# A change to a kernel

A Trainium2 kernel in raw Bass. Each change is traced through the code before it is run; then its result is given, and at the end why.

## The inputs

From the reference program:

~~~python
D_MODEL = 1024
BATCH = 1
SEQ = 1024
DEPTH = 1
DEC_BATCH = 8
DEC_SEQ = 1
PAST_LEN = 8192
PAGE_SIZE = 128
MIX_WIDTH = D_MODEL
SB_WIDTH = MIX_WIDTH // 2
SSM_WIDTH = MIX_WIDTH - SB_WIDTH
SB_HEAD_DIM = 64
SB_HEADS = SB_WIDTH // SB_HEAD_DIM
SB_BIAS_INIT = -8.0
SSM_GROUP = 16
SSM_GROUPS = SSM_WIDTH // SSM_GROUP
SSM_STATE = 64
D_FF = 2816
N_MEM = 256
X_HEADS = 4
X_HEAD_DIM = D_MODEL // X_HEADS
Q_BLOCK = 128
EPS = 1e-6
DT_MIN = 0.001
DT_MAX = 0.1
A_RE_CLIP = -1e-4
kernel_name = 'hymba_stickbreak_s5_macaron_step'
F32 = jnp.float32
~~~

The reference program's inputs, by name, type and shape:

~~~text
x_prompt: float32 [1, 1024, 1024]
x_sample: float32 [8, 1, 1024]
cache_k: float32 [1, 640, 128, 8, 64]
cache_v: float32 [1, 640, 128, 8, 64]
state_ssm_re: float32 [1, 8, 32, 64]
state_ssm_im: float32 [1, 8, 32, 64]
cache_mem_k: float32 [1, 8, 256, 4, 256]
cache_mem_v: float32 [1, 8, 256, 4, 256]
page_table: int32 [8, 64]
mem_prompt: float32 [1, 256, 1024]
g_ffn1: float32 [1, 1024]
w_ffn1_gate: float32 [1, 1024, 2816]
w_ffn1_up: float32 [1, 1024, 2816]
w_ffn1_down: float32 [1, 2816, 1024]
g_mix: float32 [1, 1024]
w_in: float32 [1, 1024, 2048]
sb_bias: float32 [1, 8]
ssm_a_re: float32 [1, 32, 64]
ssm_a_im: float32 [1, 32, 64]
ssm_log_dt: float32 [1, 32]
ssm_b_re: float32 [1, 32, 64, 16]
ssm_b_im: float32 [1, 32, 64, 16]
ssm_c_re: float32 [1, 32, 16, 64]
ssm_c_im: float32 [1, 32, 16, 64]
ssm_d: float32 [1, 512]
w_glu: float32 [1, 512, 512]
b_glu: float32 [1, 512]
g_sb_out: float32 [1, 512]
g_ssm_out: float32 [1, 512]
w_out: float32 [1, 1024, 1024]
g_xattn: float32 [1, 1024]
g_mem: float32 [1, 1024]
w_xq: float32 [1, 1024, 1024]
w_xk: float32 [1, 1024, 1024]
w_xv: float32 [1, 1024, 1024]
w_xo: float32 [1, 1024, 1024]
g_ffn2: float32 [1, 1024]
w_ffn2_gate: float32 [1, 1024, 2816]
w_ffn2_up: float32 [1, 1024, 2816]
w_ffn2_down: float32 [1, 2816, 1024]
g_final: float32 [1024]
~~~

## The kernel

This version passes the check below. Parts that the changes do not touch are left out, as marked.

~~~python
import math
from contextlib import ExitStack
import concourse.bass as bass
from concourse import mybir
from concourse.alu_op_type import AluOpType as ALU
F32 = mybir.dt.float32
F32R = mybir.dt.float32r
I32 = mybir.dt.int32
ACT = mybir.ActivationFunctionType
AX = mybir.AxisListType
ds = bass.ds
P = 128
EPS = 1e-6
KD = 8
NP = 1024
NS = 8
NT = NP + NS
D = 1024
FF = 2816
# ... lines 20 to 26 left out
class Stream:
# ... lines 28 to 32 left out
    def credits_dve(self, dve):
        dve.sem_inc(self.lo_done, RAW_RING)
    def load(self, eng, n, c, src, shape=None):
        eng.wait_ge(self.lo_done, n + 1)
        dst = self.k.raw[:, c % RAW_RING, 0:self.width]
        if shape:
            dst = dst.rearrange("p (k m) -> p k m", k=shape)
        eng.dma_start(dst, src).then_inc(self.landed[c % RAW_RING], 16)
    def hi(self, act, n, c, turn, free=None, used=None):
# ... lines 42 to 44 left out
        act.activation(self.k.whi[c % W_RING][:, 0:self.width], self.k.raw[:, c % RAW_RING, 0:self.width], ACT.Copy).then_inc(self.hi_done, 1)
    def lo(self, dve, n, c):
        dve.wait_ge(self.hi_done, n + 1)
        dve.tensor_tensor(self.k.wlo[c % W_RING][:, 0:self.width], self.k.raw[:, c % RAW_RING, 0:self.width],
                          self.k.whi[c % W_RING][:, 0:self.width].bitcast(F32), ALU.subtract).then_inc(self.lo_done, 1)
    def ready(self, pe, n):
        pe.wait_ge(self.lo_done, n + 1 + RAW_RING)
def each_unit(eng, count, body):
    full = count // 6
    if full > 1:
        with eng.Fori(0, full) as i:
            for c in range(6):
                body(i * 6 + c, c, i * 3 + (c // 2 + 1))
    elif full:
# ... lines 59 to 62 left out
def three_passes(pe, out, whi, wlo, rhi, rlo, first, last):
    pe.matmul(out, whi, rhi, start=first, stop=False)
    pe.matmul(out, whi, rlo, start=False, stop=False)
    return pe.matmul(out, wlo, rhi, start=False, stop=last)
class Norm:
# ... lines 68 to 73 left out
    def act(self, act):
# ... lines 75 to 84 left out
        for t in range(len(self.tiles) + 1):
# ... lines 86 to 98 left out
            elif self.lo is not None:
# ... lines 100 to 108 left out
    def dve(self, v):
# ... lines 110 to 117 left out
        for m in range(total):
            t, k = divmod(m, B)
# ... lines 120 to 143 left out
class Late:
# ... lines 145 to 149 left out
    def at(self, m):
        t, k = divmod(m, KD)
# ... lines 152 to 207 left out
class Project:
    def __init__(self, k, name, count, src, hi, lo, tiles, banks, blocks=KD, late=None):
# ... lines 210 to 213 left out
        self.drained = k.sem(f"{name}_drained")
        assert 6 * len(tiles) % len(banks) == 0 and (count < 12 or count % 6 >= 3)
    def bank(self, c, t):
        return self.banks[(c * len(self.tiles) + t) % len(self.banks)]
    def units(self, eng, body):
# ... lines 219 to 221 left out
        else:
            each_unit(eng, self.count, body)
    def sp(self, sp):
        self.units(sp, lambda n, c, turn: self.w.load(sp, n, c, self.src(n, c, turn - 1), self.blocks))
    def credits_dve(self, v):
        self.w.credits_dve(v)
    def credits_drain(self, eng):
        eng.sem_inc(self.drained, len(self.banks))
    def act(self, act, drain=None, ahead=True):
        T = len(self.tiles)
        def hi(n, c, turn):
            self.w.hi(act, n, c, turn, self.summed, n * T + T)
        def step(n, c, turn):
            self.half = turn - 1
            if drain:
                for t, (t0, size) in enumerate(self.tiles):
                    act.wait_ge(self.summed, n * T + (t + 1 + W_RING * T))
                    drain(n, c, t, t0, size, self.bank(c, t))
# ... lines 240 to 270 left out
    def dve(self, v, drain=None, ahead=True):
        T = len(self.tiles)
        def step(n, c, turn):
            if drain:
                for t, (t0, size) in enumerate(self.tiles):
# ... lines 276 to 278 left out
                    drain(n, c, t, t0, size, self.bank(c, t))
# ... lines 280 to 284 left out
    def pe(self, pe):
        T = len(self.tiles)
        pe.sem_inc(self.summed, W_RING * T)
        def step(n, c, turn):
            self.w.ready(pe, n)
            for t, (t0, size) in enumerate(self.tiles):
                pe.wait_ge(self.drained, n * T + (t + 1))
                for k in range(self.blocks):
                    if self.late and n == 0:
                        self.late.operand(pe, t, k)
                    i = three_passes(pe, self.k.ps[self.bank(c, t)][:, 0:size],
                                     self.k.whi[c % 3][:, k * P:(k + 1) * P], self.k.wlo[c % 3][:, k * P:(k + 1) * P],
                                     self.hi_[:, k, t0:t0 + size], self.lo_[:, k, t0:t0 + size], k == 0,
                                     k == self.blocks - 1)
                i.then_inc(self.summed, 1)
                if self.late and n == 1:
                    self.late.sums(pe, t)
        self.units(pe, step)
class Timetable:
    PER_GROUP = 12
    TICKS = 132
    PERIOD = 15
    CHUNKS = 32
    QUADS = 16
    V_TICKS = 13
    WEIGHED_HERE = 6
# ... lines 311 to 319 stand in the diff
    def quads(self, t):
        b, at = divmod(t - self.VALUES - (self.PERIOD - 1), self.PERIOD)
        if not (0 <= b < self.WEIGHED_HERE and at < self.V_TICKS):
            return range(0)
        return range(b * self.QUADS + at * self.QUADS // self.V_TICKS,
                     b * self.QUADS + (at + 1) * self.QUADS // self.V_TICKS)
    def weighed(self, t, after):
        b = self.sample(t, after)
        return None if b is None or b >= self.WEIGHED_HERE else b
    def quads_before(self, t):
        return sum(len(self.quads(x)) for x in range(t))
class Decode:
    PAGES = 64
    KC = 2
    KR = 4
    VR = 8
    def __init__(self, k, name):
        self.k, a = k, k.a
        self.keys = a["cache_k"].rearrange("g p n -> p g n")
        self.values = a["cache_v"].rearrange("g p n -> p g n")
        self.kt = k.at(f"{name}_kt", [P, self.KR, self.KC * 512])
        self.vt = k.at(f"{name}_vt", [P, self.VR, 512])
        self.q = k.at(f"{name}_q", [P, 512])
# ... lines 343 to 351 left out
        self.pages = k.at(f"{name}_pages", [1, NS * self.PAGES], I32)
# ... lines 353 to 356 left out
        self.v_in = [k.sem(f"{name}_v_in{r}") for r in range(self.VR)]
# ... lines 358 to 367 left out
        self.v_used = k.sem(f"{name}_v_used")
# ... lines 369 to 371 left out
    def load_tables(self, sp):
        sp.dma_start(self.pages[:, :], self.k.a["page_table"].rearrange("b g -> (b g)").rearrange("(a n) -> a n", a=1)).then_inc(self.tables_in, 16)
        sp.dma_start(self.bias[:, :], self.k.a["sb_bias"].rearrange("(a n) -> a n", a=1).to_broadcast([P, NS])).then_inc(self.tables_in, 16)
        sp.wait_ge(self.tables_in, 32)
    def load_k(self, sp, n):
        b, c = divmod(n, 32)
# ... lines 378 to 383 left out
        for j in range(self.KC):
            at = b * self.PAGES + c * self.KC + j
            page = sp.value_load(self.pages[0:1, at:at + 1], min_val=0, max_val=639)
            sp.dma_start(self.kt[:, n % self.KR, j * 512:(j + 1) * 512], self.keys[:, ds(page, 1), :]).then_inc(self.k_in[n % self.KR], 16)
# ... lines 388 to 403 left out
    def load_v(self, pool, n):
        if n >= self.VR:
            pool.wait_ge(self.v_used, n // 4 - self.VR // 4 + 1)
        page = pool.value_load(self.pages[0:1, n:n + 1], min_val=0, max_val=639)
        pool.dma_start(self.vt[:, n % self.VR], self.values[:, ds(page, 1), :]).then_inc(self.v_in[n % self.VR], 16)
    def score(self, v, n):
        b, c = divmod(n, 32)
# ... lines 411 to 440 left out
        last = 8 * (self.PAGES - 1)
# ... lines 442 to 452 left out
    def own_heads(self, v, b):
        v.wait_ge(self.v_used, (b + 1) * 16)
# ... lines 455 to 468 left out
    def weights(self, act, b):
# ... lines 470 to 473 left out
        elif b:
            act.wait_ge(self.v_used, b * 16)
# ... lines 476 to 493 left out
    def weigh(self, pe, n):
        b, quad = divmod(n, 16)
        if quad == 0:
# ... lines 497 to 499 left out
        for c in range(4):
            p = n * 4 + c
            pe.wait_ge(self.v_in[p % self.VR], (p // self.VR + 1) * 16)
            i = pe.matmul(self.k.ps[6][32 * c:32 * c + 32, :], self.w[:, quad * 32:(quad + 1) * 32], self.vt[:, p % self.VR],
                          start=quad == 0, stop=quad == 15)
        i.then_inc(self.v_used, 1)
# ... lines 506 to 511 left out
class Values:
    VR = 8
    FIRST = Timetable.WEIGHED_HERE
    COUNT = NS - FIRST
    BANKS = (6, 7)
    def __init__(self, k, vt, w, own, mask, pages):
        self.k, self.vt, self.w, self.own, self.mask, self.pages = k, vt, w, own, mask, pages
        self.values = k.a["cache_v"].rearrange("g p n -> p g n")
        self.pages_in, self.weights_in, self.consts, self.v_used, self.own_done, self.columns_done, self.stored = (
            k.sem(f"late_v_{s}") for s in ("pages_in", "weights_in", "consts", "used", "own_done", "columns", "stored"))
        self.v_in = [k.sem(f"late_v_in{r}") for r in range(self.VR)]
    def load_pages(self, sp):
        sp.dma_start(self.pages[:, :], self.k.a["page_table"][self.FIRST:NS].rearrange("b g -> (b g)").rearrange("(a n) -> a n", a=1)).then_inc(self.pages_in, 16)
    def load_weights(self, sp):
        sp.wait_ge(self.k.weights_kept, 16 * self.COUNT)
        for b in range(self.COUNT):
            sp.dma_start(self.w[:, b], self.k.ws_dram[b]).then_inc(self.weights_in, 16)
    def prepare(self, pool):
        pool.memset(self.mask[:, :], 1.0).then_inc(self.consts, 1)
        for c in range(4):
            rows = self.mask[32 * c:32 * c + 32, :]
            pool.wait_ge(self.consts, 1 + 2 * c)
            pool.affine_select(out=rows, in_=rows, compare_op=ALU.is_ge, fill=0.0, base=512 * c,
                               pattern=[[1, 512]], channel_multiplier=-64).then_inc(self.consts, 1)
            pool.wait_ge(self.consts, 2 + 2 * c)
# ... lines 537 to 547 stand in the diff
            pe.wait_ge(self.weights_in, 16 * self.COUNT)
        for c in range(4):
            p = n * 4 + c
            pe.wait_ge(self.v_in[p % self.VR], (p // self.VR + 1) * 16)
            i = pe.matmul(self.k.ps[self.BANKS[b]][32 * c:32 * c + 32, :], self.w[:, b, quad * 32:(quad + 1) * 32],
                          self.vt[:, p % self.VR], start=quad == 0, stop=quad == 15)
        i.then_inc(self.v_used, 1)
    def own_heads(self, v, b):
        v.wait_ge(self.consts, 9)
        v.wait_ge(self.v_used, (b + 1) * 16)
        v.tensor_tensor(self.own[:, b], self.k.ps[self.BANKS[b]], self.mask[:, :], ALU.mult).then_inc(self.own_done, 1)
    def columns(self, pe, b):
        pe.wait_ge(self.own_done, b + 1)
        for j in range(4):
            i = pe.matmul(self.k.ps[self.BANKS[b]][:, j:j + 1], self.own[:, b, j * P:(j + 1) * P], self.k.ones[:, 0:1],
                          start=True, stop=True)
        i.then_inc(self.columns_done, 1)
    def store(self, act, b):
        act.wait_ge(self.columns_done, b + 1)
        act.activation(self.k.osT[:, :, self.FIRST + b:self.FIRST + b + 1],
                       self.k.ps[self.BANKS[b]][:, 0:4].rearrange("p (k a) -> p k a", a=1), ACT.Copy).then_inc(self.stored, 1)
class Kernel:
    def __init__(self, nc, a, o):
# ... lines 571 to 576 left out
    def at(self, name, shape, dt=F32):
# ... lines 578 to 583 left out
    def persistent(self):
# ... lines 585 to 588 left out
        self.whi = [self.at(f"whi{s}", [P, D], F32R) for s in range(W_RING)]
# ... lines 590 to 597 left out
        self.ps = [self.psum[:, b * 512:(b + 1) * 512] for b in range(8)]
# ... lines 599 to 611 left out
    def samples_ahead(self):
        nc, a, o, ps, place = self.nc, self.a, self.o, self.ps, self.place
        CH, RING, NFF, FB = 256, 5, FF // 256, FF // P
        T, L, C, G = 16, 8, 16, 32
# ... lines 616 to 667 left out
        order = [("rows", 0)]
# ... lines 669 to 676 left out
        at = {item: n for n, item in enumerate(order)}
        bank_of = lambda item: ps[5 + at[item] % 2]
        groups_of = lambda i: slice(i // 2 * 8 + i % 2, i // 2 * 8 + 8, 2)
        names = ("consts", "x_in", "rows_in", "dt_in", "b_in", "c_in", "d_in", "used", "x_ps", "x_sb", "squared", "sums", "rooted",
                 "inverse", "h", "acc_sb", "pre_ps", "silu", "g", "turned", "taken", "v", "act", "kg_added", "delta", "moved",
# ... lines 682 to 690 left out
        with nc.Block() as block:
# ... lines 692 to 746 left out
            def _(act):
# ... lines 748 to 768 left out
                def silu(c):
                    act.wait_ge(q["pre_ps"], c + 1)
                    act.activation(sg[:, c], small(c)[:, 0:2 * NS], ACT.Silu)
                    act.activation(up[:, c], small(c)[:, 2 * NS:4 * NS], ACT.Copy).then_inc(q["silu"], 1)
# ... lines 773 to 795 left out
                for c in range(NFF):
# ... lines 797 to 800 left out
                    if c:
                        silu(c - 1)
# ... lines 803 to 811 left out
                silu(NFF - 1)
# ... lines 813 to 816 left out
                def hi(m):
                    t, k = divmod(m, KD)
# ... lines 819 to 843 left out
            def _(v):
# ... lines 845 to 985 left out
                v.wait_ge(q["silu"], NFF)
# ... lines 987 to 1033 left out
            def _(pe):
# ... lines 1035 to 1052 left out
                def pre(c):
                    pe.wait_ge(q["acc_sb"], c + 1)
                    if c >= 2:
                        pe.wait_ge(q["silu"], c - 1)
# ... lines 1057 to 1137 left out
                def out_rows(b):
# ... lines 1139 to 1141 left out
                    elif b >= 2:
                        pe.wait_ge(q["rows_sb"], b - 1)
                    mm(ps[5 + b % 2][0:NS, :], sel[:, :], ac[:, b], start=True, stop=True).then_inc(q["rows_ps"], 1)
                for c in range(8):
                    n = IN0 + c
                    if c == 4:
                        pe.wait_ge(q["p_scaled"], 2 * KD)
                    pe.wait_ge(landed[n % RING], 16 * (n // RING + 1))
                    for k in range(KD):
                        r = 32 * (k % 4)
                        i = mm(ps[BANKS_IN[c // 2]][r:r + 32, c % 2 * CH:(c % 2 + 1) * CH], hT[:, 1, k], wide_view(n)[:, k], start=k < 4, stop=k >= 4)
                    i.then_inc(q["used"], 1)
                    if c % 2 and c > 1:
                        out_rows(c // 2 - 1)
                out_rows(3)
    def ffn1(self):
        nc, a, ps = self.nc, self.a, self.ps
        self.cursor = self.arena
        name, tiles, gate, up, down = "ffn", PROMPT_TILES, a["w_ffn1_gate"], a["w_ffn1_up"], a["w_ffn1_down"]
        T, N, GROUPS, DOWNS, DR = 2, NP, FF // 256, 2 * KD, 2
        plan = Timetable()
        hhi, hlo = self.hhi, self.hlo
        self.cursor += 2 * 4 * KD * N
        ghi = self.at(f"{name}_ghi", [P, 2, N], F32R)
# ... lines 1166 to 1172 stand in the diff
        up_ps = self.sem(f"{name}_up_ps")
        silu = self.sem(f"{name}_silu")
        g_done = self.sem(f"{name}_g_done")
        g_hi = self.sem(f"{name}_g_hi")
        g_lo = self.sem(f"{name}_g_lo")
        down_ps = self.sem(f"{name}_down_ps")
        drained = self.sem(f"{name}_drained")
        def weight_unit(n):
            i, c = divmod(n, 6)
            if c < 4:
                return (gate, up)[c % 2].rearrange("(k p) n -> p k n", p=P)[:, :, i * 256 + c // 2 * P:i * 256 + (c // 2 + 1) * P], 8
            return down.rearrange("(b p) n -> p b n", p=P)[:, i * 2 + c - 4:i * 2 + c - 3, :], 1
        def split_in(t):
            i, at = divmod(t, plan.PER_GROUP)
            if at == 0:
                return [i * 6 + 1, i * 6 + 2] if i else [2]
            n = {2: 3, 4: 4, 6: 5, 8: 6}.get(at)
            return [] if n is None or i * 6 + n >= GROUPS * 6 else [i * 6 + n]
        ticks = range(plan.TICKS)
        with nc.Block() as block:
            @block.sync
            def _(sp):
                def load(n):
                    if n < GROUPS * 6:
                        src, parts = weight_unit(n)
                        w.load(sp, n, n % 6, src, parts)
                d.load_tables(sp)
                for n in range(4):
                    load(n)
                for n in range(d.KR):
                    d.load_k(sp, n)
                for t in ticks:
                    for n in split_in(t):
                        load(n + RAW_RING)
                    for n in plan.chunks(t):
                        if n + d.KR < NS * plan.CHUNKS:
                            d.load_k(sp, n + d.KR)
            @block.gpsimd
            def _(pool):
                d.prepare(pool)
                begun = 0
                for t in ticks:
                    until = min(4 * plan.quads_before(t) + d.VR, plan.WEIGHED_HERE * d.PAGES)
                    for n in range(begun, until if t >= plan.PERIOD + 2 else 0):
# ... lines 1217 to 1219 left out
            def _(act):
                act.sem_inc(silu, T)
# ... lines 1222 to 1226 left out
                def silu_tile(i, f, t):
                    act.wait_ge(gate_ps, i * (2 * T) + (f * T + t + 1))
                    act.wait_ge(g_done, i * (2 * T) + (f * T + t + 1))
                    act.activation(sg[:, t], ps[GATE[t]], ACT.Silu).then_inc(silu, 1)
                def g_hi_tile(i, f, t):
                    act.wait_ge(g_done, i * (2 * T) + (f * T + t + 1 + T))
                    act.wait_ge(down_ps, i * DOWNS + 1)
# ... lines 1234 to 1241 left out
                for t in ticks:
                    i, at = divmod(t, plan.PER_GROUP)
                    base = i * (2 * T)
                    if at == 0:
                        if i:
                            hi(i * 6 + 1, down_ps, i * DOWNS + 1)
                        hi(i * 6 + 2, down_ps, i * DOWNS + 1)
                    elif at == 1:
                        silu_tile(i, 0, 0)
                    elif at == 2:
                        silu_tile(i, 0, 1)
                        hi(i * 6 + 3, gate_ps, base + T)
                    elif at == 3:
                        g_hi_tile(i, 0, 0)
                    elif at == 4:
                        g_hi_tile(i, 0, 1)
                        hi(i * 6 + 4, up_ps, base + T)
                    elif at == 5:
                        silu_tile(i, 1, 0)
                    elif at == 6:
                        silu_tile(i, 1, 1)
                        hi(i * 6 + 5, gate_ps, base + 2 * T)
                    elif at == 7:
                        g_hi_tile(i, 1, 0)
                    elif at == 8:
                        hi(i * 6 + 6, up_ps, base + 2 * T)
                        g_hi_tile(i, 1, 1)
                    beside(t)
                for t in range(plan.TICKS, plan.TICKS + plan.PERIOD):
                    beside(t)
                act.wait_ge(self.weights_kept, 16 * (NS - plan.WEIGHED_HERE))
            @block.vector
            def _(v):
# ... lines 1275 to 1281 stand in the diff
                    v.wait_ge(up_ps, i * (2 * T) + (f * T + t + 1))
                    v.wait_ge(silu, i * (2 * T) + (f * T + t + 1 + T))
                    v.wait_ge(g_lo, i * (2 * T) + (f * T + t + 1))
                    v.tensor_tensor(gt[:, t], sg[:, t], ps[UP[t]], ALU.mult).then_inc(g_done, 1)
                def g_lo_tile(i, f, t):
                    v.wait_ge(g_hi, i * (2 * T) + (f * T + t + 1))
                    part = slice(t * 512, (t + 1) * 512)
                    v.tensor_tensor(glo[:, f, part], gt[:, t], ghi[:, f, part].bitcast(F32), ALU.subtract).then_inc(g_lo, 1)
                def beside(t):
                    if (b := plan.sample(t, plan.SOFT)) is not None:
                        d.softplus(v, b)
                    if (b := plan.sample(t, plan.LATER)) is not None:
                        d.later_pages(v, b)
                    if (b := plan.sample(t, plan.LOGW)) is not None:
                        d.log_weights(v, b)
                    if (b := plan.weighed(t, plan.OWN)) is not None:
                        d.own_heads(v, b)
                def drain(i, m):
# ... lines 1300 to 1306 stand in the diff
                    chunks = iter(plan.chunks(t))
                    tiles_down = iter(range(4 * (at - 8), 4 * (at - 7)) if at >= 8 else ())
                    def drain_next():
                        m = next(tiles_down, None)
                        if m is not None:
                            drain(i, m)
                    def score_next():
                        n = next(chunks, None)
                        if n is not None:
                            d.score(v, n)
                            drain_next()
                            d.score_heads(v, n)
                            drain_next()
                    if at in (3, 4):
                        g_tile(i, 0, at - 3)
                    elif at in (7, 8):
                        g_tile(i, 1, at - 7)
                    for n in split_in(t):
                        w.lo(v, n, n % 6)
                    beside(t)
                    score_next()
                    if at in (4, 5):
                        g_lo_tile(i, 0, at - 4)
                    elif at in (7, 8):
                        g_lo_tile(i, 1, at - 7)
                    score_next()
                    score_next()
                    for m in tiles_down:
                        drain(i, m)
                    if (b := plan.sample(t, 0)) is not None:
                        d.add_bias(v, b)
                for t in range(plan.TICKS, plan.TICKS + plan.PERIOD):
                    beside(t)
            @block.tensor
            def _(pe):
                pe.sem_inc(down_ps, 1)
                def unit_tile(i, c, t):
                    f, is_up = divmod(c, 2)
                    if t == 0:
# ... lines 1346 to 1351 stand in the diff
                                            hlo[:, k, t * 512:(t + 1) * 512], k == 0, k == KD - 1)
                    last.then_inc(up_ps if is_up else gate_ps, 1)
                def down_tile(i, m):
                    t, k = divmod(m, KD)
                    if m == 0:
                        w.ready(pe, i * 6 + 4)
# ... lines 1358 to 1366 stand in the diff
                def beside(t):
                    for n in plan.quads(t):
                        d.weigh(pe, n)
                    if (b := plan.weighed(t, plan.COLUMNS)) is not None:
                        d.columns(pe, b)
                    if (b := plan.sample(t, plan.SUMS)) is not None:
                        d.page_sums(pe, b)
                    if (b := plan.sample(t, plan.TRI)) is not None:
                        d.within_page(pe, b)
                for t in ticks:
                    i, at = divmod(t, plan.PER_GROUP)
                    if at < 8:
                        unit_tile(i, at // 2, at % 2)
                    else:
                        for m in range(4 * (at - 8), 4 * (at - 7)):
                            down_tile(i, m)
                    beside(t)
                for t in range(plan.TICKS, plan.TICKS + plan.PERIOD):
                    beside(t)
    def ffn(self, name, tiles, gate, up, down, gain):
        nc, a, ps = self.nc, self.a, self.ps
        self.cursor = self.arena
        T = len(tiles)
        N = tiles[-1][0] + tiles[-1][1]
        GROUPS = FF // 256
# ... lines 1392 to 1399 left out
        DR = 2
        GATE = list(range(T))
        UP = list(range(T, 2 * T))
        DOWN = [2 * T, 2 * T + 1]
# ... lines 1404 to 1409 left out
        late = Late(self, f"{name}_n", tiles, lambda k, t0, n: self.xT[:, k, t0:t0 + n],
                    lambda k: self.gains[:, gain, k:k + 1], hhi, hlo, square, acc, root, mean, DOWN)
# ... lines 1412 to 1415 left out
        silu = self.sem(f"{name}_silu")
        g_done = self.sem(f"{name}_g_done")
# ... lines 1418 to 1420 left out
        drained = self.sem(f"{name}_drained")
        added = self.sem(f"{name}_added")
        def gate_unit(wt, i, f):
            return wt.rearrange("(k p) n -> p k n", p=P)[:, :, ds(i * 256 + f * P, P)]
        def down_unit(i, f):
            return down.rearrange("(b p) n -> p b n", p=P)[:, ds(i * 2 + f, 1), :]
        def groups(eng, body):
            body(0, False)
            with eng.Fori(1, GROUPS - 1) as i:
                body(i, False)
            body(GROUPS - 1, True)
        with nc.Block() as block:
            @block.sync
            def _(sp):
                def body(i, last):
                    def unit(c, j, e):
                        if j is None or isinstance(j, int) and j > GROUPS - 1:
                            return
                        if c < 4:
                            w.load(sp, j * 6 + c, c, gate_unit((gate, up)[c % 2], j, c // 2), 8)
                        else:
                            w.load(sp, j * 6 + c, c, down_unit(j, c - 4), 1)
# ... lines 1443 to 1447 left out
                for c in range(4):
                    w.load(sp, c, c, gate_unit((gate, up)[c % 2], 0, c // 2), 8)
                groups(sp, body)
            @block.gpsimd
            def _(pool):
                pool.sem_inc(added, DR)
                def body(i, last):
                    for m in range(TILES_DOWN):
                        t, k = divmod(m, KD)
                        t0, n = tiles[t]
                        x = self.xT[:, k, t0:t0 + n]
                        pool.wait_ge(drained, i * TILES_DOWN + (m + 3))
                        pool.tensor_tensor(x, x, dt_[:, m % DR, 0:n], ALU.add).then_inc(added, 1)
                groups(pool, body)
            @block.scalar
            def _(act):
                act.sem_inc(silu, T)
                act.sem_inc(drained, 2)
# ... lines 1466 to 1474 left out
                def silus(i, f):
                    for t, (t0, n) in enumerate(tiles):
                        act.wait_ge(gate_r, i * (2 * T) + (f * T + t + 1 + T))
                        act.wait_ge(g_done, i * (2 * T) + (f * T + t + 1))
                        act.activation(sg[:, t, 0:n], gr[:, t, 0:n], ACT.Silu).then_inc(silu, 1)
                def g_his(i, f):
                    for t, (t0, n) in enumerate(tiles):
                        act.wait_ge(g_done, i * (2 * T) + (f * T + t + 1 + T))
                        act.wait_ge(down_ps, i * TILES_DOWN + 1)
                        act.activation(ghi[:, f, t0:t0 + n], gt[:, t, 0:n], ACT.Copy).then_inc(g_hi, 1)
                def body(i, last):
# ... lines 1486 to 1496 left out
                    for m in range(TILES_DOWN):
# ... lines 1498 to 1500 left out
                        act.activation(dt_[:, m % DR, 0:n], ps[DOWN[m % 2]][:, 0:n], ACT.Copy,
                                       scale=0.5).then_inc(drained, 1)
# ... lines 1503 to 1506 left out
            def _(v):
                w.credits_dve(v)
                v.sem_inc(g_done, T)
                v.sem_inc(g_lo, T)
                v.sem_inc(gate_r, T)
                v.sem_inc(up_r, T)
# ... lines 1513 to 1519 left out
                def gates(i, f):
                    for t, (t0, n) in enumerate(tiles):
# ... lines 1522 to 1524 left out
                        v.wait_ge(silu, i * (2 * T) + (f * T + t + 1))
                        v.tensor_tensor(gr[:, t, 0:n], ps[GATE[t]][:, 0:n], late.inverse_rms(t), ALU.mult).then_inc(gate_r, 1)
                def gs(i, f):
                    for t, (t0, n) in enumerate(tiles):
                        v.wait_ge(up_ps, i * (2 * T) + (f * T + t + 1))
                        v.wait_ge(g_lo, i * (2 * T) + (f * T + t + 1))
                        v.tensor_tensor(gt[:, t, 0:n], ps[UP[t]][:, 0:n], late.inverse_rms(t), ALU.mult).then_inc(up_r, 1)
                    for t, (t0, n) in enumerate(tiles):
                        v.wait_ge(silu, i * (2 * T) + (f * T + t + 1 + T))
                        v.wait_ge(up_r, i * (2 * T) + (f * T + t + 1 + T))
                        v.tensor_tensor(gt[:, t, 0:n], gt[:, t, 0:n], sg[:, t, 0:n], ALU.mult).then_inc(g_done, 1)
# ... lines 1536 to 1554 left out
            def _(pe):
                pe.sem_inc(down_ps, 1)
                def unit(i, c):
                    f, is_up = divmod(c, 2)
                    w.ready(pe, i * 6 + c)
                    for t, (t0, n) in enumerate(tiles):
                        pe.wait_ge(up_r if is_up else gate_r, i * (2 * T) + (f * T + t + 1))
                        bank = (UP if is_up else GATE)[t]
                        for k in range(KD):
                            if isinstance(i, int) and i == 0 and c == 0:
                                late.operand(pe, t, k)
                            last = three_passes(pe, ps[bank][:, 0:n], self.whi[c % 3][:, k * P:(k + 1) * P],
# ... lines 1567 to 1571 left out
                def body(i, last):
# ... lines 1573 to 1576 left out
                    for m in range(TILES_DOWN):
                        t, k = divmod(m, KD)
# ... lines 1579 to 1581 left out
                        pe.wait_ge(drained, i * TILES_DOWN + (m + 1))
                        for f in range(2):
                            j = three_passes(pe, ps[DOWN[m % 2]][:, 0:n], self.whi[1 + f][:, k * P:(k + 1) * P],
# ... lines 1585 to 1588 left out
    def project_in(self):
# ... lines 1590 to 1600 left out
        proj = Project(self, "in", 16, lambda n, c, half: a["w_in"].rearrange("(k p) n -> p k n", p=P)[:, :, ds(n * P, P)],
                       hhi, hlo, PROMPT_TILES, [0, 1, 2, 3, 4, 5], late=late)
        with nc.Block() as block:
# ... lines 1604 to 1610 left out
            def _(v):
                proj.credits_dve(v)
                proj.credits_drain(v)
                def drain(n, c, t, t0, size, bank):
                    v.tensor_tensor(self.qkvu[:, n, t0:t0 + size], self.ps[bank][:, 0:size], late.inverse_rms(t),
                                    ALU.mult).then_inc(proj.drained, 1)
# ... lines 1617 to 1620 left out
    def attention(self):
        nc, a, o, ps = self.nc, self.a, self.o, self.ps
# ... lines 1623 to 1640 left out
        S = {n: self.sem(f"at_{n}") for n in names}
# ... lines 1642 to 1658 left out
        with nc.Block() as block:
# ... lines 1660 to 1749 left out
            def _(pe):
# ... lines 1751 to 1766 left out
                def turn(item):
                    n = number[item]
                    if n >= 2:
                        before = items[n - 2]
                        if before[0] == "rows":
                            pe.wait_ge(S["v_rows" if before[2] else "k_rows"], before[1] * 2 + before[3] + 1)
                        else:
                            pe.wait_ge(S["taken"], sum(x[0] == "turn" for x in items[:n - 1]))
# ... lines 1775 to 1787 left out
                def values(s):
# ... lines 1789 to 1793 left out
                    pe.wait_ge(S["taken"], sum(x[0] == "turn" for x in items[:number[of_step(s)[-1]] + 1]))
# ... lines 1795 to 1802 left out
                for i in range(STEPS + 3):
# ... lines 1804 to 1812 left out
                    if i >= 3:
                        values(i - 3)
    def ssm(self):
        nc, a, o, ps = self.nc, self.a, self.o, self.ps
        T, L, C, G = 16, 8, 16, 32
# ... lines 1818 to 1835 left out
        S = [place("s_S0", [P, T, SW], 33), place("s_S1", [P, T, SW], 21, ring=True)]
# ... lines 1837 to 1842 left out
        late_v = Values(self, place("s_vt", [P, Values.VR, 512], 99), place("s_vw", [P, Values.COUNT, 512], 41.25),
                        place("s_vown", [P, Values.COUNT, 512], 56), place("s_vmask", [P, 512], 29.25, ring=True),
                        place("s_vpages", [1, Values.COUNT * 64], 80.125, I32))
        glu = Project(self, "glu", 4, lambda n, c, half: a["w_glu"].rearrange("(k p) n -> p k n", p=P)[:, :, n * P:(n + 1) * P],
                      ghi, glo, ALL_TILES, [0, 1, 2, 3, 4, 5], blocks=4)
        names = ("gm_in", "rot_in", "ck_in", "smalls_in", "u_in", "toep_in", "cleared", "quad", "taken", "v", "ystores", "split_hi",
                 "split_lo", "gated")
        q = {n: self.sem(f"s_{n}") for n in names}
        groups_of = lambda i: slice(i // 2 * 8 + i % 2, i // 2 * 8 + 8, 2)
        quads, kinds = 0, {}
        for kind, n in (("U", 8), ("X", 11), ("gsum", 16), ("final", 1), ("y", 8), ("ysample", 8), ("turn", 9)):
            kinds[kind] = quads
            quads += n
        with nc.Block() as block:
            @block.sync
            def _(sp):
                late_v.load_pages(sp)
                sp.wait_ge(q["cleared"], 1)
                sp.dma_start(Us[0:NS, :, 0], self.us_dram.rearrange("b (g c) -> b g c", c=C)).then_inc(q["u_in"], 16)
                sp.dma_start(Us[32:32 + NS, :, L - 1], self.us_dram.rearrange("b (g c) -> b g c", c=C)).then_inc(q["u_in"], 16)
                for i in range(2):
                    sp.dma_start(gm[i][:, :, :].rearrange("p t n -> p (t n)"), self.gm_dram[i]).then_inc(q["gm_in"], 16)
                for i in range(2):
                    sp.dma_start(rot[i][:, :, :].rearrange("p t n -> p (t n)"), self.rot_dram[i]).then_inc(q["rot_in"], 16)
                sp.dma_start(smalls[:, :], self.smalls_dram).then_inc(q["smalls_in"], 16)
                for i in range(2):
                    sp.dma_start(ck[i][:, :, :, :].rearrange("p t k c -> p (t k c)"), self.ck_dram[i]).then_inc(q["ck_in"], 16)
                sp.wait_ge(q["cleared"], 2)
                taps = self.kg_dram.rearrange("c (g n) -> c g n", g=G)
                for l in range(L):
# ... lines 1873 to 1878 stand in the diff
                for j, dst in enumerate(("ssm_re_sample", "ssm_im_sample")):
                    sp.dma_start(o[dst].rearrange("b (t x) -> (b t) x", x=P), srows[:, 2 + j]).then_inc(q["ystores"], 16)
                sp.wait_ge(q["taken"], kinds["turn"])
                glu.sp(sp)
                sp.wait_ge(q["ystores"], 64)
            @block.gpsimd
            def _(pool):
                pool.memset(Us[:, :, :], 0.0).then_inc(q["cleared"], 1)
# ... lines 1887 to 1894 stand in the diff
                def take(kind, i, out, in_, func=ACT.Copy, last=True, **kw):
                    act.wait_ge(q["quad"], kinds[kind] + i + 1)
                    ins = act.activation(out, in_, func, **kw)
                    if last:
                        ins.then_inc(q["taken"], 1)
                def bank(kind, i):
                    return ps[(kinds[kind] + i) % 4]
                for i in range(8):
                    take("U", i, U[:, :, i], bank("U", i).rearrange("p (g c) -> p g c", c=C))
                for i in range(11):
                    n = min(3, G - 3 * i)
                    take("X", i, X[:, 3 * i:3 * i + n].rearrange("p g n -> p (g n)"), bank("X", i)[:, 0:n * XW])
                for i in range(16):
                    b = bank("gsum", i)[:, 0:2 * XW].rearrange("p (i n) -> p i n", i=2)
                    for j in range(2):
                        take("gsum", i, S[j][:, i, 1:SW], b[:, j, 0:P], last=False)
                    take("gsum", i, gsm[:, :, i], b[:, :, XW - NS:XW])
                take("final", 0, srows[0:T, 0:2].rearrange("p i x -> p (i x)"), bank("final", 0)[0:T, 0:2 * P], last=False)
                take("final", 0, srows[:, 2:4].rearrange("p i x -> p (i x)"), bank("final", 0)[:, 2 * P:4 * P])
                for i in range(8):
                    take("y", i, yg[:, :, :].rearrange("p l (g c) -> p g l c", c=C)[:, groups_of(i)],
                         bank("y", i).rearrange("p (g l c) -> p g l c", g=4, l=L), ACT.Gelu_apprx_tanh)
                for i in range(8):
                    take("ysample", i, ys[:, :].rearrange("p (g c) -> p g c", c=C)[:, groups_of(i)],
                         bank("ysample", i)[0:NS].rearrange("p (g n) -> p g n", g=4)[:, :, 0:C], ACT.Gelu_apprx_tanh)
                for b in range(Values.COUNT):
                    late_v.store(act, b)
                for i in range(8):
                    take("turn", i, gT[:, :, i:NP:L], bank("turn", i).rearrange("p (k n) -> p k n", k=4))
                take("turn", 8, gT[:, :, NP:NT], bank("turn", 8)[:, 0:4 * NS].rearrange("p (k n) -> p k n", k=4))
                act.wait_ge(q["taken"], kinds["turn"] + 9)
# ... lines 1926 to 1928 left out
                def gate(n, c, tt, t0, size, bank_):
# ... lines 1930 to 1932 left out
                    act.activation(sig[:, m % 2, 0:size], ps[bank_][:, 0:size], ACT.Sigmoid,
                                   bias=self.b_glu[:, n:n + 1]).then_inc(glu.drained, 1)
                glu.act(act, gate, ahead=False)
            @block.vector
            def _(v):
# ... lines 1938 to 1960 left out
                v.wait_ge(q["taken"], kinds["gsum"] + 16)
# ... lines 1962 to 1986 left out
                for b in range(Values.COUNT):
                    late_v.own_heads(v, b)
# ... lines 1989 to 1991 left out
                def gated(n, c, tt_, t0, size, bank_):
                    m = n * 3 + tt_
                    v.wait_ge(glu.drained, 6 + m + 1)
# ... lines 1995 to 1998 left out
            def _(pe):
                def quad(kind, i):
                    n = kinds[kind] + i
# ... lines 2002 to 2004 left out
                def done(ins):
                    ins.then_inc(q["quad"], 1)
                mm, turn = pe.matmul, pe.transpose
                for l in range(8):
                    b = quad("U", l)
# ... lines 2010 to 2012 left out
                pe.wait_ge(q["taken"], kinds["X"])
                pe.wait_ge(q["u_in"], 32)
                for i in range(11):
                    b = quad("X", i)
# ... lines 2017 to 2021 left out
                pe.wait_ge(q["taken"], kinds["gsum"])
                pe.wait_ge(q["gm_in"], 32)
                for t_ in range(T):
                    b = quad("gsum", t_)
# ... lines 2026 to 2029 left out
                quads_of_values = iter(range(Values.COUNT * 16))
                def weigh(count):
                    for _ in range(count):
                        n = next(quads_of_values, None)
                        if n is not None:
                            late_v.weigh(pe, n)
                weigh(14)
                pe.wait_ge(q["v"], self.ssm_states)
                b = quad("final", 0)
# ... lines 2039 to 2045 left out
                for kind in ("y", "ysample"):
                    for i in range(8):
                        b = quad(kind, i)
# ... lines 2049 to 2064 left out
                for b in range(Values.COUNT):
                    late_v.columns(pe, b)
                pe.wait_ge(q["taken"], kinds["turn"])
                for l in range(8):
                    b = quad("turn", l)
# ... lines 2070 to 2072 left out
                b = quad("turn", 8)
# ... lines 2074 to 2076 left out
                pe.wait_ge(q["taken"], kinds["turn"] + 9)
# ... lines 2078 to 2086 left out
    def memory(self):
        nc, a, o, ps = self.nc, self.a, self.o, self.ps
# ... lines 2089 to 2103 left out
        proj = Project(self, "m", 16, lambda n, c, half: view(("w_xk", "w_xv")[c % 2])[:, :, ds(half * P, P)],
# ... lines 2105 to 2107 left out
        with nc.Block() as block:
# ... lines 2109 to 2117 left out
            def _(act):
# ... lines 2119 to 2125 left out
                def drain(n, c, t, t0, size, bank):
                    dst = (self.mkT, mvT)[c % 2]
                    act.activation(dst[:, ds(proj.half, 1), :], ps[bank][:, 0:size].rearrange("p (a n) -> p a n", a=1),
                                   ACT.Copy).then_inc(proj.drained, 1)
# ... lines 2130 to 2141 left out
            def _(pe):
# ... lines 2143 to 2152 left out
                pe.wait_ge(proj.drained, 16 + 3)
# ... lines 2154 to 2161 left out
    def add_product(self, name, weight, hi, lo, norm=None, before=None):
        nc, a = self.nc, self.a
        proj = Project(self, name, KD, lambda n, c, half: a[weight].rearrange("(k p) n -> p k n", p=P)[:, :, ds(n * P, P)],
                       hi, lo, ALL_TILES, [0, 1, 2, 3, 4, 5])
        with nc.Block() as block:
# ... lines 2167 to 2170 left out
            def _(act):
                proj.act_ahead(act)
                if before:
                    before(act)
# ... lines 2175 to 2178 left out
            def _(v):
# ... lines 2180 to 2184 left out
                def add(n, c, t, t0, size, bank):
                    x = self.xT[:, ds(n, 1), t0:t0 + size]
                    v.tensor_tensor(x, x, self.ps[bank][:, 0:size].rearrange("p (a n) -> p a n", a=1), ALU.add).then_inc(proj.drained, 1)
# ... lines 2188 to 2210 left out
    def cross_queries(self):
# ... lines 2212 to 2221 left out
        proj = Project(self, "xq", KD, lambda n, c, half: a["w_xq"].rearrange("(k p) n -> p k n", p=P)[:, :, ds(n * P, P)],
                       self.xhi, self.xlo, ALL_TILES, [0, 1, 2, 3, 4, 5], late=late)
        with nc.Block() as block:
# ... lines 2225 to 2231 left out
            def _(v):
                proj.credits_dve(v)
                proj.credits_drain(v)
                def drain(n, c, t, t0, size, bank):
                    v.tensor_tensor(self.qT[:, n, t0:t0 + size], self.ps[bank][:, 0:size], late.inverse_rms(t),
                                    ALU.mult).then_inc(proj.drained, 1)
# ... lines 2238 to 2241 left out
    def cross(self):
        nc, a, ps, place = self.nc, self.a, self.ps, self.place
# ... lines 2244 to 2258 left out
        names = ("q_ps", "q_rows", "q_stored", "sc_ps", "maxed", "exped", "scaled", "turned", "pT", "pv", "o_hi", "o_lo",
                 "product", "reduced", "v_used", "consts", "s_ps", "s_dve", "s_exp", "s_turned", "padded", "all_v", "kept",
# ... lines 2261 to 2264 left out
        with nc.Block() as block:
            @block.sync
            def _(sp):
                def load(n):
                    if n >= 4:
                        if n - 4 < NS:
                            sp.wait_ge(q["reduced"], n - 3)
                        else:
                            sp.wait_ge(q["v_used"], n - 4 - NS + 1)
                    src = a["cache_mem_k" if n < NS else "cache_mem_v"][n % NS].rearrange("(b p) n -> p b n", p=P)
                    sp.dma_start(cache[:, n % 4], src).then_inc(cache_in[n % 4], 16)
                for n in range(4):
                    load(n)
# ... lines 2278 to 2280 left out
                for n in range(2 * NS):
# ... lines 2282 to 2285 left out
                    if n + 4 < 2 * NS:
                        load(n + 4)
# ... lines 2288 to 2305 left out
            def _(act):
# ... lines 2307 to 2309 left out
                for i in range(GR + 2):
# ... lines 2311 to 2324 left out
                    if i >= 2:
                        h, half = divmod(i - 2, 2)
# ... lines 2327 to 2335 left out
            def _(v):
                v.tensor_reduce(sel[:, :], self.ident[0:32, 0:32].rearrange("p (h b) -> p b h", b=NS), AX.X, ALU.add).then_inc(q["kept"], 1)
                for i in range(GR + 2):
# ... lines 2339 to 2353 left out
                    if i >= 2:
                        h, half = divmod(i - 2, 2)
# ... lines 2356 to 2377 left out
            def _(pe):
# ... lines 2379 to 2381 left out
                for i in range(GR + 2):
                    if i < GR:
                        h, half = divmod(i, 2)
# ... lines 2385 to 2419 left out
                for b in range(NS):
# ... lines 2421 to 2426 left out
                    ins.then_inc(q["all_v"] if b == NS - 1 else q["v_used"], 1)
# ... lines 2428 to 2432 left out
        nc, o, ps, place = self.nc, self.o, self.ps, self.place
# ... lines 2434 to 2524 left out
~~~

## The check

Each version is built for the chip and then run in the instruction-level simulator with its race detector on. The run must end, and the outputs must be finite and agree with the reference within bounds. A version can fail by a data race, a semaphore race, a deadlock, NaN or inf, wrong values, a read of memory that it has not written, or a refusal by the build. The simulator fills memory that was never written with NaN and refuses most reads of bytes that still belong to an earlier tile.

## Change 1, to the kernel above

~~~diff
--- before.py
+++ after.py
@@ -311,9 +311,14 @@
     KEEP, SOFT, SUMS, LATER, TRI, LOGW, WEIGH, VALUES = range(1, 9)
     OWN = COLUMNS = VALUES + V_TICKS
     STORE = OWN + 1
+    ROOM = (19, 29, 24, 27, 19, 27, 24, 24, 8, 18, 18, 18)
     def chunks(self, t):
-        span = NS * self.PERIOD
-        return range(min(t, span) * NS * self.CHUNKS // span, min(t + 1, span) * NS * self.CHUNKS // span)
+        b, at = divmod(t, self.PERIOD)
+        if b >= NS:
+            return range(0)
+        room = [self.ROOM[(b * self.PERIOD + x) % self.PER_GROUP] for x in range(self.PERIOD)]
+        return range(b * self.CHUNKS + self.CHUNKS * sum(room[:at]) // sum(room),
+                     b * self.CHUNKS + self.CHUNKS * sum(room[:at + 1]) // sum(room))
     def sample(self, t, after):
         b, rest = divmod(t - after + 1, self.PERIOD)
         return b - 1 if rest == 0 and 1 <= b <= NS else None
@@ -537,11 +542,12 @@
             pool.affine_select(out=rows, in_=rows, compare_op=ALU.is_ge, fill=0.0, base=63 - 512 * c,
                                pattern=[[-1, 512]], channel_multiplier=64).then_inc(self.consts, 1)
         pool.wait_ge(self.pages_in, 16)
-    def load(self, pool, n):
-        if n >= self.VR:
-            pool.wait_ge(self.v_used, n // 4 - self.VR // 4 + 1)
-        page = pool.value_load(self.pages[0:1, n:n + 1], min_val=0, max_val=639)
-        pool.dma_start(self.vt[:, n % self.VR], self.values[:, ds(page, 1), :]).then_inc(self.v_in[n % self.VR], 16)
+    def load(self, eng, parity):
+        for n in range(parity, self.COUNT * 64, 2):
+            if n >= self.VR:
+                eng.wait_ge(self.v_used, n // 4 - self.VR // 4 + 1)
+            page = eng.value_load(self.pages[0:1, n:n + 1], min_val=0, max_val=639)
+            eng.dma_start(self.vt[:, n % self.VR], self.values[:, ds(page, 1), :]).then_inc(self.v_in[n % self.VR], 16)
     def weigh(self, pe, n):
         b, quad = divmod(n, 16)
         if n == 0:
@@ -1166,7 +1172,9 @@
         glo = self.at(f"{name}_glo", [P, 2, N], F32R)
         sg = self.at(f"{name}_silu", [P, T, 512])
         gt = self.at(f"{name}_g", [P, T, 512])
-        GATE, UP, DOWN = (0, 1), (2, 3), (4, 5)
+        GATE, UP = (0, 1), (2, 3)
+        DOWN = (4, 5, 0, 1, 2, 3, 4, 5, 0, 1, 2, 3, 4, 5, 2, 3)
+        last_down = lambda bank: max(m for m in range(DOWNS) if DOWN[m] == bank)
         d = Decode(self, name)
         w = Stream(self, name)
         gate_ps = self.sem(f"{name}_gate_ps")
@@ -1275,7 +1283,6 @@
                 w.credits_dve(v)
                 v.sem_inc(g_done, T)
                 v.sem_inc(g_lo, T)
-                v.sem_inc(drained, DR)
                 w.lo(v, 0, 0)
                 w.lo(v, 1, 1)
                 def g_tile(i, f, t):
@@ -1300,7 +1307,7 @@
                     tile, k = divmod(m, KD)
                     x = self.xT[:, k, tile * 512:(tile + 1) * 512]
                     v.wait_ge(down_ps, i * DOWNS + (m + 2))
-                    v.scalar_tensor_tensor(out=x, in0=ps[DOWN[m % DR]], scalar=0.5, in1=x, op0=ALU.mult,
+                    v.scalar_tensor_tensor(out=x, in0=ps[DOWN[m]], scalar=0.5, in1=x, op0=ALU.mult,
                                            op1=ALU.add).then_inc(drained, 1)
                 for t in ticks:
                     i, at = divmod(t, plan.PER_GROUP)
@@ -1346,6 +1353,8 @@
                         w.ready(pe, i * 6 + c)
                     pe.wait_ge(g_done if is_up else silu, i * (2 * T) + (f * T + t + 1))
                     bank = (UP if is_up else GATE)[t]
+                    if f == 0 and i:
+                        pe.wait_ge(drained, (i - 1) * DOWNS + last_down(bank) + 1)
                     for k in range(KD):
                         last = three_passes(pe, ps[bank], self.whi[c % 3][:, k * P:(k + 1) * P],
                                             self.wlo[c % 3][:, k * P:(k + 1) * P], hhi[:, k, t * 512:(t + 1) * 512],
@@ -1358,9 +1367,17 @@
                         w.ready(pe, i * 6 + 5)
                     if k == 0:
                         pe.wait_ge(g_lo, i * (2 * T) + (2 * T + t + 1))
-                    pe.wait_ge(drained, i * DOWNS + (m + 1))
+                    before = [x for x in range(m) if DOWN[x] == DOWN[m]]
+                    if before:
+                        pe.wait_ge(drained, i * DOWNS + before[-1] + 1)
+                    elif DOWN[m] in GATE:
+                        pe.wait_ge(silu, i * (2 * T) + (T + DOWN[m] - GATE[0] + 1 + T))
+                    elif DOWN[m] in UP:
+                        pe.wait_ge(g_done, i * (2 * T) + (T + DOWN[m] - UP[0] + 1 + T))
+                    elif i:
+                        pe.wait_ge(drained, (i - 1) * DOWNS + last_down(DOWN[m]) + 1)
                     for f in range(2):
-                        j = three_passes(pe, ps[DOWN[m % 2]], self.whi[1 + f][:, k * P:(k + 1) * P],
+                        j = three_passes(pe, ps[DOWN[m]], self.whi[1 + f][:, k * P:(k + 1) * P],
                                          self.wlo[1 + f][:, k * P:(k + 1) * P], ghi[:, f, t * 512:(t + 1) * 512],
                                          glo[:, f, t * 512:(t + 1) * 512], f == 0, f == 1)
                     j.then_inc(down_ps, 1)
@@ -1873,6 +1890,8 @@
                     sp.dma_start(toep[l * C:(l + 1) * C, :, l * C:P], taps[:, :, 0:(L - l) * C]).then_inc(q["toep_in"], 16)
                 sp.wait_ge(q["quad"], kinds["gsum"])
                 late_v.load_weights(sp)
+                sp.wait_ge(late_v.pages_in, 16)
+                late_v.load(sp, 1)
                 sp.wait_ge(q["taken"], kinds["final"] + 1)
                 for j, dst in enumerate(("ssm_re_prompt", "ssm_im_prompt")):
                     sp.dma_start(o[dst].rearrange("g p -> (g p)").rearrange("(r x) -> r x", x=P), srows[0:T, j]).then_inc(q["ystores"], 16)
@@ -1887,8 +1906,7 @@
                 pool.memset(toep[:, :, :], 0.0).then_inc(q["cleared"], 1)
                 late_v.prepare(pool)
                 pool.wait_ge(q["quad"], kinds["final"])
-                for n in range(Values.COUNT * 64):
-                    late_v.load(pool, n)
+                late_v.load(pool, 0)
             @block.scalar
             def _(act):
                 glu.credits_drain(act)
~~~

### Trace

1. The hunks, in order.
- `Timetable.chunks`: score chunks are spread by `ROOM` weights within each sample's 15 ticks. Touches the timing of `load_k`, `score` and `add_bias`.
- `Values.load`: now a loop over `n` of one parity on any engine. Touches `vt` slots, `v_in`, `v_used`, `pages`.
- `ffn1` banks: `DOWN` becomes 16 entries over PSUM banks 0 to 5; `last_down` is new.
- The credit `v.sem_inc(drained, DR)` is removed.
- `drain` reads `ps[DOWN[m]]`.
- `unit_tile` waits on `drained` when `f == 0 and i`.
- `down_tile` waits on `drained`, `silu` or `g_done`, and writes `ps[DOWN[m]]`.
- `ssm` SP: waits on `pages_in`, then loads the odd pages.
- `ssm` Pool: loads the even pages only.

2. `chunks`. For b=0, `room` is the 12 entries (sum 255) plus 19, 29, 24, total 327. The edges `32*cum//327` run 1, 4, 7, 9, 11, 14, 16, 18, 19, 21, 23, 24, 26, 29, 32. At most 3 per tick, and the DVE calls `score_next()` three times. Can a tick get 4? The smallest total is 255+8+18+18=299 (b=4, start 60%12=0 gives 327; starts cycle 0, 3, 6, 9, giving 327, 328, 311, 309). The largest share is 32*29/309=3.003, so start 9 needs a hand run. Room 18,18,18,19,29,24,27,19,27,24,24,8,18,18,18; cumulative 18,36,54,73,102,126,153,172,199,223,247,255,273,291,309; edges 1,3,5,7,10,13,15,17,20,23,25,26,28,30,32. The maximum is 3. For totals 311 and above, 32*29/311=2.98 caps a tick at 3. No chunk is dropped, and each sample still ends at `at`=14, where `plan.sample(t, 0)` triggers `add_bias`.

3. `drained` without credit: after drain (i, m) it holds i*16+m+1. `last_down`: bank 0→8, 1→9, 2→14, 3→15, 4→12, 5→13. For i=1, the gate write to bank 0 waits `drained>=9`, met by drain (0,8); the up write to bank 3 waits 16, drain (0,15). For f=1 the older waits on `silu` and `g_done` order the write after the f=0 reader, which itself follows those drains.

4. `down_tile`, group i. m=0, bank 4, waits (i-1)*16+13; m=1 waits (i-1)*16+14; nothing for i=0. m=2, bank 0: `silu >= 4i+5`. With credit 2, silu tile (i,1,0) brings the count to 2+4i+3=4i+5, and it is the last reader of bank 0. m=3 waits 4i+6, tile (i,1,1). m=4 and m=5 wait `g_done` 4i+5 and 4i+6, the `g_tile(i,1,·)` reads of banks 2 and 3. m=6 has `before[-1]`=0 and waits 16i+1; m=14 waits on drain 10, m=15 on drain 11. Every bank write follows its last reader by a semaphore. In group 10, m=15 waits 172, reachable since `drained` ends at 176.

5. A cycle in `ffn1`? The PE issues m=0..3 in tick 8. `silu_tile(i,1,·)` runs at ticks 5 and 6; `g_tile(i,1,1)` is the first DVE act of tick 8, ahead of the drains, and needs only the up write of tick 7. Each `drained` wait names an earlier m whose `down_ps` increment has been issued. The PE may now run six tiles ahead instead of two; `ghi` and `whi` reuse is still held by `down_ps >= i*DOWNS+1`. These waits are looser than before and form no cycle.

6. `Values.load` slots. COUNT=2, so n runs 0..127. VR=8 is even, so slots 0,2,4,6 belong to Pool and 1,3,5,7 to SP; each `v_in[r]` has one issuing queue. n=9 (SP, slot 1) waits `v_used >= 2-2+1=1`, quad 0, which read p=0..3. n=127 waits 31-1=30, quad 29, which read p=119 in slot 7. Slot reuse is ordered, and a second DMA on a `v_in` cannot be in flight before the PE has passed the first wait. SP's `value_load` of `pages` follows `sp.wait_ge(late_v.pages_in, 16)`. A plain fp32 copy is legal from SP.

7. The first eight loads, n<8, have no `v_used` wait. On Pool they stand behind `pool.wait_ge(q["quad"], kinds["final"])`. `kinds`: U=0, X=8, gsum=19, final=35. So the passing code writes `vt` only after 35 quads, that is after all 16 gsum matmul groups have completed. On SP the last wait on `quad` is `sp.wait_ge(q["quad"], kinds["gsum"])`, 19, met when the X quads finish. `load_weights` waits only on `weights_kept`. SP therefore writes slots 1,3,5,7 from quad 19 on.

8. Does `vt` share bytes with something live between quads 19 and 35? `s_vt` is placed by hand at offset 99, 8*512*4 = 16 KiB per partition. The placements of `gm`, `X`, `U` are left out, as is `place`. The printed lines give this much: Pool consumes no `quad` result, so its wait on 35 has no data purpose other than freeing bytes. The same pattern guards `s_vw` at 41.25: SP waits for 19 before `load_weights`, which reads only DRAM. The gsum quads wait on `taken >= 19` and `gm_in >= 32`, so they read `X` and `gm`, and `gm` is last needed at quad 35. The one wait that held `vt` writes past the gsum matmuls is absent on the SP path. SP's DMA to `vt[:, 1]` is ordered neither after the gsum reads nor after the last ACT copies into `X` or the landing of `gm`.

9. A cycle through SP? SP now stays in the loop until `v_used >= 30` before it stores `srows` and runs `glu.sp`. The PE runs `weigh(14)` before "final"; the remaining calls are in left-out lines, but `own_heads` needs `v_used` 32 and `columns` needs `own_done`, both ahead of "turn". `srows` is read by the delayed stores, with `ystores` awaited only at SP's end in the printed lines. The PE's weighing depends on loads that depend on earlier quads only. Printed lines show no cycle.

10. Weighing. Steps 2 to 6 and 9 close on quoted lines. Step 7 shows a wait that guards Pool's first writes of `vt` and has no counterpart on SP, whose writes start 16 quads earlier. Step 8 shows that this wait serves only to keep `vt` writes behind the gsum matmuls; the overlap itself is not printed, so the finding is probable and not certain. The race detector would meet SP's unordered write of `vt[:, 1]` before any wrong value reached an output. The forecast is a data race in `ssm`.

Verdict before the run: it fails with a data race (chance of passing: 30 in 100).

### Result

The version failed with a data race.

~~~text
RaceCondition: Single-core race (core 0)
WRITE(s_vt_25516) without proper synchronization with prior op WRITE(s_gm0_25495) that updates s_gm_in to 16, but this WRITE only waited on s_gm_in >= 0 since its last clear or decrement (282 increments before that are not counted). Both are SDMA packets (numbered per (queue, engine) ring, over the whole run, in the order their producers registered them): prior is packets on HWDGE queue of SP (qSPDynamicHW) engines 0,1,2,3,4,5,6,7,8,9,10,11,12,13,14,15 (#670 on engine 0); current is packets on HWDGE queue of SP (qSPDynamicHW) engines 0,1,2,3,4,5,6,7,8,9,10,11,12,13,14,15 (#687 on engine 0): sa [cut]
Prior Instruction I-25528 :  SP DMACopy out=[dt.float32@s_gm0_25495_set:[[2048, 128], [1, 2048]]] in=[dt.float32@gm0_scratch_set:[[2048, 128], [1, 2048]]] queue=qSPDynamicHW mode=Copy oob_is_err=True cce_op=AluOpType.bypass single_packet=False ant_dge_precooked=True  update:S[s_gm_in]+=16
Current Instruction I-25562 :  SP DMACopy out=[dt.float32@s_vt_25516_set+512:[[4096, 128], [1, 512]], R64[SP_bcreg0_lo:SP_bcreg0_hi]] in=[dt.float32@in_cache_v_dram_set:R[SP_tmp_25560][[512, 128], [1, 512]], R64[SP_bcreg0_lo:SP_bcreg0_hi]] queue=qSPDynamicHW mode=Copy oob_is_err=True cce_op=AluOpType.bypass single_packet=False ant_dge_precooked=True  update:S[late_v_in1]+=16
~~~

## Trying a fix

Steps 7 and 8 found it: I-25562 is `late_v.load(sp, 1)` writing slot 1 (offset 512) over `s_gm0`, landed by I-25528, with `s_gm_in >= 0` known. SP needs Pool's wait, `quad` at 35; placed after `load_weights`, it delays only the value loads.

~~~diff
--- before.py
+++ after.py
@@ -1892,4 +1892,5 @@
                 late_v.load_weights(sp)
                 sp.wait_ge(late_v.pages_in, 16)
+                sp.wait_ge(q["quad"], kinds["final"])
                 late_v.load(sp, 1)
                 sp.wait_ge(q["taken"], kinds["final"] + 1)
~~~

At `quad` 35 the PE has passed `gm_in >= 32` and finished all gsum quads, so SP's writes follow both the landing and the reads of `gm`. The old Pool path wrote the odd slots behind this same wait. `weigh(14)` stands after the gsum loop, so the wait closes no cycle with it. The remaining risk is SP holding back `srows` stores and `glu.sp` until `v_used` reaches 30, should a left-out line need them sooner. Chance of passing: 88 in 100.

The patched version passed the check.

The run confirms that Pool's old wait, given to SP, closes the race, and that with SP in the loop the simulated run ended without deadlock; it was not run on a chip. The patch cures the fault and keeps the parity split. It gives up an overlap: SP's first four value loads no longer run beside the gsum quads. That those quads read `gm` is guessed from left-out matmul lines behind the printed `gm_in` wait.

## Why change 1 failed

The rule is in the Trainium skill, "DMA: Bandwidth & Descriptors": a shared queue does not order two DMAs' writes and is not a substitute for a wait on the full completion count. Before the change, Pool's wait for 35 quads carried the PE's `gm_in` wait to every value load. A chip could be harmed too: either write can land last, and even in issue order value pages can replace bytes of `gm[0]` before their likely use.

The trace in hindsight. Steps 7 and 8 decided it. Step 8 guessed the overlap from left-out placements; the message confirms `gm0`, against its load rather than the gsum reads. An overlap with `X` stays unshown.

Step 2, "smallest total is 255+8+18+18=299": the totals are 327, 328, 311, 309, so the smallest is 309.

Step 5, "needs only the up write": `g_tile(i,1,1)` also waits for `silu` 4i+6 and `g_lo` 4i+4. "Six tiles ahead" is only the limit: m=14 and 15 wait on drains 10 and 11, four back. "Looser than before" fails for `unit_tile`: its wait on `drained` is new.

Step 9 rested on left-out `weigh` calls, so step 10's "Steps 2 to 6 and 9 close on quoted lines" is false for it; the patched version keeps SP's loop and ended in the simulator.

To carry over. When part of a DMA loop moves to another issuing engine, list the waits that stood before the loop on the old engine and check that, for each one the moved DMAs need, the new engine has it or another wait that gives the same order, above all for first trips that skip the ring wait. With hand-placed buffers, a wait whose result the engine never reads may be what frees the destination bytes.
